# A change to a kernel

A Trainium2 kernel in raw Bass. Each change is traced through the code before it is run; then its result is given, and at the end why.

## The inputs

From the reference program:

~~~python
D_MODEL = 1024
BATCH = 1
SEQ = 256
DEPTH = 2
GRID_W = 64
CTX_LEN = 256
N_MIXERS = 2
HEAD_DIM = 64
NORM_EPS = 1e-6
ATTN_SCALE = HEAD_DIM ** -0.5
A_HEADS = 16
A_KV_HEADS = 4
A_GROUP = A_HEADS // A_KV_HEADS
A_WIDTH = A_HEADS * HEAD_DIM
A_KV_WIDTH = A_KV_HEADS * HEAD_DIM
A_IN = 2 * A_WIDTH + 2 * A_KV_WIDTH
ROPE_THETA = 10000.0
ROPE_AXIS_DIM = HEAD_DIM // 2
ROPE_HALF = ROPE_AXIS_DIM // 2
Q_BLOCK = 128
B_HEADS = 16
B_WIDTH = B_HEADS * HEAD_DIM
B_IN = 4 * B_WIDTH
WIN_R = 8
WIN_C = 16
N_A_LAYERS = (DEPTH + N_MIXERS - 1) // N_MIXERS
N_B_LAYERS = DEPTH // N_MIXERS
N_HEADS = 16
HEAD_DIM_2 = D_MODEL // N_HEADS
MOBA_BLOCK = 256
MOBA_TOPK = 3
N_BUCKETS = 32
MAX_DISTANCE = 128
D_FF = 2816
N_EXPERTS = 8
TOP_K = 2
D_FF_EXPERT = 3584
N_DENSE = (DEPTH + 1) // 2
N_MOE = DEPTH // 2
RMS_EPS = 1e-6
NEG_BIG = -1e30
_drawn_inputs = setup_inputs
def setup_inputs(seed=0):
    out = dict(first_inputs(seed))
    for name, value in second_inputs(seed + 1).items():
        if name != "x":
            out[name + "_2"] = value
    return out
def setup_inputs(seed=0):
    import zlib
    import numpy as np
    out = dict(_drawn_inputs(seed))
    spreads = {}
    factors = {'norm_g': 8.0,
     'a_q_norm_g': 4.456,
     'a_k_norm_g': 8.0,
     'b_rpb': 34.095,
     'final_norm_2': 7.937}
    for name, (base, spread) in spreads.items():
        noise = np.random.default_rng([zlib.crc32(name.encode()), seed]).standard_normal(out[name].shape)
        drawn = base * np.exp(spread * noise) if base else spread * noise
        out[name] = __import__('jax').numpy.asarray(drawn.astype(out[name].dtype))
    for name, factor in factors.items():
        out[name] = (out[name] * factor).astype(out[name].dtype)
    return out
~~~

## The kernel

This version passes the check below. Parts that the changes do not touch are left out, as marked.

~~~python
from contextlib import ExitStack
import numpy as np
import concourse.bass as bass
from concourse import mybir
ALU = mybir.AluOpType
ACT = mybir.ActivationFunctionType
AX = mybir.AxisListType
F32 = mybir.dt.float32
F32R = mybir.dt.float32r
I32 = mybir.dt.int32
U32 = mybir.dt.uint32
P = 128
# ... lines 13 to 16 left out
HEADS, HD = 16, 64
PAIRS = HEADS // 2
# ... lines 19 to 31 left out
T5W = 384
# ... lines 33 to 51 left out
def shape_constants():
# ... lines 53 to 65 left out
    keep = np.concatenate([np.eye(P), np.where(strict > 0, 0.0, NEG), near, strict], 1).astype(f)
    once = np.concatenate([cos64[0], cos64[1], sin64[0], sin64[1]], 1).astype(f)
    n = np.maximum(TOK - 1 - np.arange(T5W), 0)
# ... lines 69 to 84 left out
def build(nc, A, out):
    scratch = nc.dram_tensor("t5_rows", [HEADS, T5W], F32, kind="Internal").ap()
# ... lines 87 to 98 left out
        for cb in blocks:
# ... lines 100 to 135 left out
    columns_by_half("b_out", b_w_out)
# ... lines 137 to 156 left out
    blocks_of = {"a_in": [4] * 5, "a_out": [4] * 2, "b_in": [4] * 8, "b_out": [2] * 2, "qkv0": [4, 4, 2, 4, 4, 2],
                 "o0": [2] * 2, "qkv1": [4, 4, 2, 4, 4, 2], "o1": [2] * 2}
    group_engine, group_at = [], {}
    used_by = [None] * NS
    single = 0
    whole_units = [n for n in range(NS) if n not in {unit_at[f"mod{l}", c, half] for l, blocks in MODS for c in blocks for half in range(2)}]
    def splits_before(n):
        return sum(m < n for m in whole_units)
    def beyond(m, n):
        return whole_units[min(splits_before(m + 1) + n, len(whole_units)) - 1] + 1
    for name in ("mod0", "a_in", "a_out", "b_in", "b_out", "qkv0", "o0", "ff", "qkv1", "o1"):
        group_at[name] = len(group_engine)
        def mod_used(q, *which):
            l, blocks = MODS[q]
            for s in which:
                for half in range(2):
                    used_by[unit_at[f"mod{l}", blocks[s], half]] = ("w_used", single + 2 * which.index(s) + half + 1)
            return 2 * len(which)
        if name == "mod0":
            single = mod_used(0, 0, 1)
            continue
        if name == "ff":
            for j in range(HF):
                for kind in (1, 3):
                    group_engine.append("dve")
                    used_by[ff_at[kind, j]] = ("group_product_ready", len(group_engine))
                single += 1
                used_by[ff_at[2, j]] = ("w_used", single)
# ... lines 185 to 191 stand in the diff
            continue
        for pos, n in enumerate(blocks_of[name]):
            cb = BLOCK_ORDER[name][pos] if name in BLOCK_ORDER else pos
            if (name, pos) == ("a_in", 0):
                single += mod_used(*mods_between[name, pos])
            single += 1
            group_engine += ["dve" if name[1:] in ("_out", "0", "1") or name[:3] == "qkv" and cb < 4 else "act"] * n
            used_by[unit_at[name, cb, 0]] = ("w_used", single)
            used_by[unit_at[name, cb, 1]] = ("group_product_ready", len(group_engine))
            if (name, pos) == ("a_out", 1):
                single += mod_used(*mods_between[name, pos])
            if (name, pos) in mods_after:
                single += mod_used(*mods_after[name, pos])
            if (name, pos) == ("a_out", 1):
                single += mod_used(*mods_in_norm)
# ... lines 207 to 215 stand in the diff
            return []
        steps = [(name, pos, half, i) for pos in (2, 3, 4, 5) for half in range(2) for i in range(blocks_of[name][pos])]
        first = sum(sum(c) for c in PIECES[:j])
        if part is None:
            return steps[first:first + sum(PIECES[j])]
        first += sum(PIECES[j][:part])
        return steps[first:first + PIECES[j][part]]
    def pairs_at(j, part=None):
        parts = OUT_PAIRS.get(j, ([], [], []))
        return parts[part] if part is not None else parts[0] + parts[1] + parts[2]
    def step_unit(name, pos, half):
        return unit_at[name, BLOCK_ORDER[name][pos] if name in BLOCK_ORDER else pos, half]
    def units_ready(st, i):
        name, out = filled[st]
        done = unit_at[name, QKV_ORDER[1], 1] + 1
        for j in range(i + 1):
            for _, pos, half, k in fill(st, j):
                if k == blocks_of[name][pos] - 1:
                    done = step_unit(name, pos, half) + 1
            if (PAIRS // 2 - 1, 1) in pairs_at(j):
                done = unit_at[out, 1, 0] + 1
        return done + 3
    def units_by(st, j):
        if (PAIRS // 2 - 1, 1) in pairs_at(j, 0):
            return unit_at[filled[st][1], 1, 1] + 1
        return units_ready(st, j - 1)
# ... lines 242 to 244 left out
    B_ROUNDS = 2 * PAIRS
    B_HALF_SPLITS = [14, 15]
    def b_units_by(j, low=False):
        return at["b_out"] + 1 + sum(j >= r for r in ((4, 8, B_HALF_SPLITS[1], B_ROUNDS + 2) if low else (4, 8, 13, 16)))
# ... lines 249 to 251 left out
    with top:
# ... lines 253 to 259 left out
        bank = [top.enter_context(nc.psum_tensor(f"bank{i}", [P, 512], F32)) for i in range(8)]
# ... lines 261 to 278 left out
        eye = ident[:, 0:P]
# ... lines 280 to 287 left out
        w_hi = sb("w_hi", [P, NSPLIT, UW], F32R)
# ... lines 289 to 308 left out
        q_a = sb("q_a", [P, PAIRS, 2 * TOK], F32, lay_a)
# ... lines 310 to 320 left out
        with ExitStack() as attended_place:
            att_b_hi = sb("att_b_hi", [P, PAIRS, TOK], F32R, attended_place)
            att_b_lo = sb("att_b_lo", [P, PAIRS, 2 * TOK], F32R, attended_place)
        q_b = sb("q_b", [P, PAIRS, TOK], F32, lay_b)
        k_b = sb("k_b", [P, PAIRS, 2 * TOK], F32, lay_b)
# ... lines 326 to 330 left out
        with ExitStack() as attended_place:
            att_hi = sb("att_hi", [P, PAIRS, TOK], F32R, attended_place)
            att_lo = sb("att_lo", [P, PAIRS, TOK], F32R, attended_place)
        q_2 = sb("q_2", [P, PAIRS, TOK], F32, lay_2)
        k_2 = sb("k_2", [P, PAIRS, TOK], F32, lay_2)
        v_2 = sb("v_2", [P, TT, D], F32, lay_2)
        bias_t = sb("bias_t", [P, HEADS // 2, T5W], F32, lay_2)
# ... lines 338 to 440 left out
        def result_bank(t, last=False):
# ... lines 442 to 475 left out
        hi_ready, lo_ready, w_used = sem("w_hi_ready"), sem("w_lo_ready"), sem("w_used")
# ... lines 477 to 480 left out
        def attention_plan():
            plans = {}
            ua = []
            for p in range(PAIRS):
# ... lines 485 to 487 left out
            for p in range(PAIRS):
                for par in range(2):
                    ua.append((2 * p + par, [(t, TOK + t * P, TOK, TOK, t * TOK) for t in range(TT)], PAIRS + p))
            plans["a"] = ua
            plans["b"] = [u for u in ua if u[2] < PAIRS]
            plans["s"] = [(h, [(0, 0, 0, P, 0), (1, P, 0, TOK, P)], h // 2) for h in range(HEADS)]
# ... lines 494 to 498 left out
        def attended(part, st, p):
# ... lines 500 to 504 left out
            return ring[:, p % PAIRS, p // PAIRS * TOK:(p // PAIRS + 1) * TOK]
# ... lines 506 to 512 left out
            return (k_b if st == "b" else k_2)[par:par + HD, h // 2, k0:k0 + n]
        def value_operand(st, h, chunk):
            if st == "a":
                return v_a[:, chunk, h // 4 * HD:h // 4 * HD + HD]
            return (v_b if st == "b" else v_2)[:, chunk, h * HD:h * HD + HD]
        norm_tiles = {"n0": 4, "n1": 4, "f1": 2, "n2": 2, "n3": 2, "n4": 2, "n5": 2, "n6": 2}
        whole = ("n0", "n1", "n2", "n3", "n4")
        rooted_late = ("n2", "n3", "n4")
        signals = {"squares": norm_tiles, "mean": {st: 1 for st in norm_tiles}, "root": {st: 1 for st in norm_tiles},
                   "diag": {st: norm_tiles[st] for st in whole}}
        for role in ("transposed", "h_full", "h_hi", "h_lo"):
            signals[role] = {st: CH for st in whole}
        signals["h_full"] = {"n0": CH // 2, "n1": CH // 2}
        for role in ("root_spread", "root_kept"):
            signals[role] = {st: 1 for st in rooted_late}
        for role in ("negmax", "exp"):
            signals[role] = {st: len(plans[st]) for st in "abm"}
        for role in ("scores", "prob", "prob_turned", "prob_t", "mixed"):
            signals[role] = {st: len(plans[st]) for st in "absm"}
        for role in ("gated", "out_hi", "out_lo"):
            signals[role] = {st: plans[st][-1][2] + 1 for st in "absm"}
        stage_sem = {role: sem(role) for role in signals}
        def reached(st, role, n):
            stages = list(signals[role])
            return stage_sem[role], sum(signals[role][s] for s in stages[:stages.index(st)]) + n
# ... lines 538 to 543 stand in the diff
            return work[:, 0, :] if i % 4 == 3 else prob[:, i % 4, :]
        def prob_t_slot(u):
            return (prob_t[:, 0, :], prob_t[:, 1, :], work[:, 1, :], work[:, 3, :])[u % 4]
        def gated_half(p):
            return work[:, 2, p % 2 * TOK:(p % 2 + 1) * TOK]
        def mixed_home(p):
            return bank[(1, 2)[p % 2]][:, 0:TOK]
        def near_bias(h):
            s = h % NEAR_RING
            if s >= 4:
                return near_x[:, s - 4]
            return xs[:, TT + s // 2, s % 2 * 512:(s % 2 + 1) * 512].rearrange("p (t n) -> p t n", t=TT)
        def t5_bias(h):
            if h < HEADS // 2:
                return [(0, 0, P, bias_t[:, h, 0:P]), (1, P, TOK, bias_t[:, h, P:T5W])]
            c = TT * (h - HEADS // 2)
            return [(0, 0, P, bias_b[:, c, TOK:TOK + P]), (1, P, TOK, bias_b[:, c + 1, TOK:2 * TOK])]
        def softplus_slot(h):
            return softplus[:, h % 4, 0:T5W]
        def weight_slot(h):
            return stick[:, h % 4, 0:T5W]
        def qk_slot(j):
            return z_a[:, 4 + j % 4, :]
        def mod_bank(q):
            return bank[7 if q else 3]
# ... lines 569 to 598 left out
        def _(sp):
            def load_unit(n):
                ap, a = units[n]
                if n in norm_units:
                    sp.wait_ge(*reached("a", "gated", 2 * PAIRS))
# ... lines 604 to 624 left out
            def load_t5_bias():
                sp.wait_ge(sem("t5_rows_stored"), 16)
                for h in range(HEADS):
                    for t, c0, n, dst in t5_bias(h):
                        src = bass.AP(scratch.tensor, h * T5W + P * (1 - t), [[1, P], [1, n]])
# ... lines 630 to 667 left out
            sp.wait_ge(sem("m_bias_used"), HEADS // 2)
            for m in (2, 3):
                load_expert_unit(m, 0)
            sp.wait_ge(sem("m_bias_used"), HEADS)
# ... lines 672 to 674 left out
            sp.wait_ge(*reached("m", "mixed", HEADS))
# ... lines 676 to 698 left out
        def _(act):
            state = {"split": 0}
# ... lines 701 to 715 left out
            load(work[0:BUCKETS, 2, 0:T5W], A["onehot"], "t5_landed")
            load(work[0:BUCKETS, 3, 0:HEADS], A["rel_bias_2"], "t5_landed")
            load(qk_g[:, 0, :], bass.AP(A["a_q_norm_g"].tensor, 0, [[0, P], [1, HD]]), "qk_gain_landed")
            load(qk_g[:, 1, :], bass.AP(A["a_k_norm_g"].tensor, 0, [[0, P], [1, HD]]), "qk_gain_landed")
            def split(upto):
                while state["split"] < min(upto, NS):
                    m = state["split"]
                    state["split"] += 1
                    if m not in whole_units:
                        continue
                    act.wait_ge(*raw_landed(m))
                    if splits_before(m) >= NSPLIT:
                        wait_used(act, whole_units[splits_before(m) - NSPLIT])
                    nc.scalar.activation(w_hi[:, split_slot(m), :], raw_unit(m), ACT.Copy).then_inc(hi_ready, 1)
# ... lines 730 to 737 left out
            nc.scalar.activation(prob[0:HEADS, 0, 0:TOK], bank[7][0:HEADS, 0:TOK], ACT.Copy).then_inc(sem("t5_copied"), 1)
            act.wait_ge(sem("t5_copied"), 1)
            act.wait_ge(sem("cleared"), 5)
            act.dma_start(scratch, prob[0:HEADS, 0, 0:T5W]).then_inc(sem("t5_rows_stored"), 16)
            def keep_mod_row(q):
# ... lines 743 to 748 left out
                nc.scalar.activation(mod_row_of(q)[:], mod_bank(q)[:], ACT.Copy).then_inc(sem("mod_row_ready"), 1)
# ... lines 750 to 756 left out
            def norm(st, tiles, x_done, read_before, midway=None):
# ... lines 758 to 762 left out
                for c in range(CH):
# ... lines 764 to 778 left out
                    nc.scalar.activation(h_hi[:, c, 0:tiles * P], work[:, c % 2, 0:tiles * P], ACT.Copy).then_inc(stage_sem["h_hi"], 1)
            def late_norm(st, read_before):
# ... lines 781 to 784 left out
                for c in range(CH):
                    act.wait_ge(*reached(st, "transposed", c + 1))
                    nc.scalar.activation(h_hi[:, c, 0:TOK], late_turned(c), ACT.Copy, scale=late_gain(st, c)).then_inc(stage_sem["h_hi"], 1)
# ... lines 788 to 807 left out
            def exponentials(st, j):
                for i in (2 * j, 2 * j + 1):
                    s = bank[S_BANK[st][i % 4]]
# ... lines 811 to 817 left out
            def attention_by_two(st):
                ends, n = group_ends(st), len(plans[st])
                for j in range(n // 2 + 6):
                    if 0 < j < n // 2:
                        exponentials(st, j)
                    for u in (2 * j - 4, 2 * j - 3):
# ... lines 824 to 828 left out
                        nc.scalar.activation(prob_t_slot(u), bank[T_BANK[st][u % 2]][:], ACT.Copy).then_inc(stage_sem["prob_t"], 1)
                    u = 2 * (j - 5) + 1
                    if u in ends:
                        p = ends[u]
                        act.wait_ge(*reached(st, "gated", p + 1))
                        nc.scalar.activation(attended(0, st, p), gated_half(p), ACT.Copy).then_inc(stage_sem["out_hi"], 1)
            def exponential_b(i):
# ... lines 836 to 838 left out
                nc.scalar.activation(prob_slot(i), bank[S_BANK["b"][i % 2]][:], ACT.Exp, bias=negmax[:, i % 4, 0:1],
# ... lines 840 to 844 left out
            def attention_b(evac):
                plan = plans["b"]
                for j in range(B_ROUNDS + 3):
# ... lines 848 to 850 left out
                    for u, i in ((2 * j - 2, 2 * j), (2 * j - 1, 2 * j + 1)):
                        if 0 <= u < len(plan):
# ... lines 853 to 855 left out
                            nc.scalar.activation(prob_t_slot(u), bank[T_BANK["b"][0]][:], ACT.Copy).then_inc(stage_sem["prob_t"], 1)
# ... lines 857 to 859 left out
                    if j % 2 and 0 <= (j - 3) // 2 < PAIRS:
                        p = (j - 3) // 2
                        act.wait_ge(*reached("b", "gated", p + 1))
                        nc.scalar.activation(attended(0, "b", p), gated_half(p), ACT.Copy).then_inc(stage_sem["out_hi"], 1)
            def attention_filled(st, evac):
# ... lines 865 to 867 left out
                    for name, pos, half, i in fill(st, j, part):
                        if half and QKV_ORDER[pos] >= 4:
                            evacuate(name, pos, i, evac)
                for j in range(PAIRS + 3):
                    units_now = (2 * j, 2 * j + 1) if j < PAIRS else ()
                    evacuate_part(j - 1, 2)
                    if st == "s":
                        for i in units_now:
                            act.wait_ge(*reached("s", "scores", i + 1))
                            nc.scalar.activation(softplus_slot(i), bank[S_BANK["s"][i % 2]][:, 0:T5W], ACT.Abs).then_inc(sem("s_abs"), 1)
                        for i in units_now:
                            act.wait_ge(sem("s_abs"), i + 1)
                            nc.scalar.activation(softplus_slot(i), softplus_slot(i), ACT.Exp, scale=-1.0).then_inc(sem("s_exp_abs"), 1)
                        for i in units_now:
                            act.wait_ge(sem("s_exp_abs"), i + 1)
                            nc.scalar.activation(softplus_slot(i), softplus_slot(i), ACT.Ln, bias=1.0).then_inc(sem("s_log1p"), 1)
                    else:
                        for i in units_now:
                            if i >= 4:
                                act.wait_ge(*reached("m", "prob_turned", i - 3))
                            act.wait_ge(*reached("m", "negmax", i + 1))
                            for g, (t, q0, k0, nk, c0) in enumerate(plans["m"][i][1]):
                                last = nc.scalar.activation(prob_slot(i)[:, c0:c0 + nk], bank[S_BANK["m"][i % 2]][:, c0:c0 + nk], ACT.Exp,
                                                            bias=negmax[:, i % 4, g:g + 1], accum_out=total[:, i % 4, g:g + 1])
                            last.then_inc(stage_sem["exp"], 1)
# ... lines 893 to 906 stand in the diff
                            act.wait_ge(sem("s_log_weight"), i + 1)
                            nc.scalar.activation(weight_slot(i), weight_slot(i), ACT.Exp).then_inc(stage_sem["prob"], 1)
                    split(units_by(st, j))
            norm_squares("n0", 4, lambda t: (sem("x_landed"), 32))
            keep_mod_row(0)
            split(unit_at["a_in", 0, 0] + 1)
            def second_half():
                keep_mod_row(1)
                split(unit_at["a_in", 0, 1] + 1)
            norm("n0", 4, None, None, second_half)
            act.wait_ge(sem("t5_rows_stored"), 16)
            def evac_a(cb, i, b):
                if cb < 3:
                    j = 4 * cb + i
                    if j >= 3:
                        act.wait_ge(sem("a_qk_normed"), j - 2)
                    if cb < 2:
                        return nc.scalar.activation(prob[:, j % 3, :], b[:], ACT.Copy)
                    nc.scalar.activation(v_a[:, i, :], b[:, 256:512], ACT.Copy)
                    return nc.scalar.activation(prob[:, j % 3, 0:256], b[:, 0:256], ACT.Copy)
                return nc.scalar.activation(z_a[:, (cb - 3) * 4 + i, :], b[:], ACT.Silu)
            def mods(name, cb):
                if mods_after.get((name, cb), [0, 0])[1] == 1:
                    keep_mod_row(mods_after[name, cb][0])
            def turn_a(cb):
                mods("a_in", cb)
                if 1 <= cb <= 3:
                    for tt in range(4):
# ... lines 935 to 938 left out
                        if cb - 1 < 2:
                            last = nc.scalar.activation(q_a[:, (cb - 1) * 4:cb * 4, cols], src, ACT.Copy, scale=HD ** -0.5)
                        else:
                            last = nc.scalar.activation(k_a[:, :, cols], src, ACT.Copy)
# ... lines 943 to 956 left out
            def evac_b(cb, i, b):
                c = cb % 2 * 4 + i
                if cb < 2:
                    return nc.scalar.activation(q_b[:, c, :].rearrange("p (t n) -> p t n", t=TT), flipped(b),
                                                ACT.Copy, scale=HD ** -0.5)
                if cb < 4:
                    return nc.scalar.activation(k_b[:, c, :], b[:], ACT.Copy)
                if cb < 6:
                    return nc.scalar.activation(v_b[:, i, (cb - 4) * 512:(cb - 3) * 512], b[:], ACT.Copy)
# ... lines 966 to 973 left out
            def evac_v(st):
                def evac(cb, i, b):
                    act.wait_ge(*reached(st, "diag", TT))
                    return nc.scalar.activation(v_2[:, i, (cb - 4) * 512:(cb - 3) * 512], b[:], ACT.Copy, scale=late_root(st)[:, i:i + 1])
# ... lines 978 to 988 left out
            def copy_low(g):
# ... lines 990 to 992 left out
                for i, b in enumerate(ff_banks(g)):
                    ins = nc.scalar.activation(ff_low(g, i), b[:, TOK:2 * TOK], ACT.Copy)
                ins.then_inc(sem("ff_low_copied"), 1)
            for j in range(HF):
# ... lines 997 to 1005 left out
                nc.scalar.activation(hid_hi[:, j % 2, :], hid_f[:, j % 2, :], ACT.Copy).then_inc(sem("ff_hid_hi"), 1)
# ... lines 1007 to 1019 left out
            for n, (half, t) in enumerate(((0, 0), (0, 1), (1, 0))):
                act.wait_ge(sem("n5_turned"), n + 1)
                nc.scalar.activation(turned_token(t, half), bank[4 + 2 * t + half][:], ACT.Copy).then_inc(sem("n5_turned_kept"), 1)
            squares("n5", TT, lambda t: x_done_in("o1", t), lambda t: prob[:, 0:2, :].rearrange("p a n -> p (a n)"))
            act.wait_ge(*reached("n5", "root", 1))
            for t in range(TT):
                act.wait_ge(sem("n5_gained"), t + 1)
                nc.scalar.activation(xs[:, TT + t, :], xs[:, TT + t, :], ACT.Copy, scale=stat[:, 8 + t:9 + t]).then_inc(sem("n5_h_ready"), 1)
# ... lines 1028 to 1031 left out
            def visit(v, groups, following, picked):
# ... lines 1033 to 1044 left out
                for t in range(picked):
                    ins = nc.scalar.activation(pick_gt[:, t, :], bank[t][:, 0:TOK], ACT.Copy)
                ins.then_inc(sem("pick_gt_ready"), 1)
                act.wait_ge(x_used, v * NV + NV)
                if last:
                    nc.scalar.activation(y_row[:, 0, :], result_bank(0, True), ACT.Copy).then_inc(sem("last_y_ready_act"), 1)
                else:
                    for t in range(groups):
                        ins = nc.scalar.activation(y_row[:, t, :], result_bank(t), ACT.Copy)
# ... lines 1054 to 1065 left out
            nc.scalar.activation(xs[:, TT, :], xs[:, 0, :], ACT.Copy, scale=stat[:, 8:9]).then_inc(sem("y_done"), 1)
        @block.vector
        def _(dve):
            state = {"split": 0}
# ... lines 1070 to 1074 left out
            def split(upto):
                while state["split"] < min(upto, NS):
                    m = state["split"]
                    state["split"] += 1
                    if m not in whole_units:
                        continue
                    dve.wait_ge(hi_ready, splits_before(m + 1))
                    nc.vector.tensor_tensor(w_lo[:, split_slot(m), :], raw_unit(m),
                                            w_hi[:, split_slot(m), :].bitcast(F32), ALU.subtract).then_inc(lo_ready, 1)
                while state["split"] < NS and state["split"] not in whole_units:
                    state["split"] += 1
            def split_half(m, half):
# ... lines 1087 to 1091 left out
                if half:
                    ins.then_inc(lo_ready, 1)
                    state["split"] = m + 1
# ... lines 1095 to 1098 left out
            nc.vector.memset(prob[0:HEADS, 0, TOK:T5W], NEG).then_inc(sem("cleared"), 1)
# ... lines 1100 to 1104 left out
            nc.vector.tensor_copy(future[:, 0:P], eye)
# ... lines 1106 to 1147 left out
            def norm_diag(st, tiles):
                r = roots(st, tiles)
                for t in range(tiles):
                    nc.vector.tensor_scalar(diag[:, t, :], eye, r[:, t:t + 1], None, ALU.mult).then_inc(stage_sem["diag"], 1)
# ... lines 1152 to 1156 left out
            def late_diag(st):
                for t in range(TT):
                    nc.vector.tensor_scalar(diag[:, t, :], eye, late_root(st)[:, t:t + 1], None, ALU.mult).then_inc(stage_sem["diag"], 1)
# ... lines 1160 to 1225 left out
            def attention_by_two(st, gate, read_before):
                plan = plans[st]
                ends, n = group_ends(st), len(plan)
                for j in range(n // 2 + 7):
                    for i in (2 * j, 2 * j + 1):
# ... lines 1231 to 1233 left out
                        s = bank[S_BANK[st][i % 4]]
# ... lines 1235 to 1268 left out
            def attention_b(gate):
                plan = plans["b"]
                for j in range(B_ROUNDS + 3):
                    if j < B_ROUNDS:
                        for i in (2 * j, 2 * j + 1):
                            h, segs, _ = plan[i]
                            s = bank[S_BANK["b"][i % 2]]
# ... lines 1276 to 1285 left out
                        if j in B_HALF_SPLITS:
                            split_half(at["b_out"] + 3, B_HALF_SPLITS.index(j))
# ... lines 1288 to 1306 left out
            def attention_filled(st, gate):
# ... lines 1308 to 1311 left out
                for j in range(PAIRS + 3):
                    units_now = (2 * j, 2 * j + 1) if j < PAIRS else ()
                    p = j - 2
                    evacuate_part(j - 1, 2)
                    if st == "s" and 0 <= p < PAIRS:
# ... lines 1317 to 1321 left out
                    if st == "s":
                        for i in units_now:
                            a, s = softplus_slot(i), bank[S_BANK["s"][i % 2]]
                            dve.wait_ge(sem("s_log1p"), i + 1)
                            nc.vector.scalar_tensor_tensor(a, s[:, 0:T5W], 0.0, a, ALU.max, ALU.add).then_inc(sem("s_full_softplus"), 1)
                        for i in units_now:
                            a, o = softplus_slot(i), weight_slot(i)
                            dve.wait_ge(sem("s_full_softplus"), i + 1)
                            if i >= 4:
                                dve.wait_ge(*reached("s", "prob_turned", i - 3))
                            nc.vector.tensor_tensor_scan(o[:, P - 1::-1], ones[:, 0:P], a[:, P - 1::-1], 0.0, ALU.mult, ALU.add)
                            nc.vector.tensor_tensor_scan(o[:, T5W - 1:P - 1:-1], ones[:, 0:TOK], a[:, T5W - 1:P - 1:-1], 0.0,
                                                         ALU.mult, ALU.add).then_inc(sem("s_softplus"), 1)
                        for i in units_now:
                            o, s = weight_slot(i), bank[S_BANK["s"][i % 2]]
                            dve.wait_ge(sem("s_softplus"), i + 1)
                            nc.vector.tensor_tensor(o, s[:, 0:T5W], o, ALU.subtract).then_inc(sem("s_log_weight"), 1)
                    else:
                        for i in units_now:
                            h, segs, _ = plans["m"][i]
                            s = bank[S_BANK["m"][i % 2]]
                            dve.wait_ge(sem("t5_bias_landed"), 32 * HEADS)
                            dve.wait_ge(*reached("m", "scores", i + 1))
                            for t, c0, nk, b in t5_bias(h):
                                ins = nc.vector.tensor_tensor(s[:, c0:c0 + nk], s[:, c0:c0 + nk], b, ALU.add)
                            ins.then_inc(sem("m_bias_used"), 1)
                        for i in units_now:
                            s = bank[S_BANK["m"][i % 2]]
                            dve.wait_ge(sem("m_bias_used"), i + 1)
                            if i >= 4:
                                dve.wait_ge(*reached("m", "exp", i - 3))
# ... lines 1353 to 1358 stand in the diff
                            dve.wait_ge(*reached(st, "out_hi", p - 1))
                            dve.wait_ge(*reached(st, "out_lo", p - 1))
                        gate(p, bank[O_BANK[st][0]][:, 0:TOK], gated_half(p)).then_inc(stage_sem["gated"], 1)
                    if 0 <= p < PAIRS:
                        dve.wait_ge(*reached(st, "out_hi", p + 1))
                        dve.wait_ge(*reached(st, "gated", p + 1))
                        nc.vector.tensor_tensor(attended(1, st, p), gated_half(p), attended(0, st, p).bitcast(F32), ALU.subtract)\
                          .then_inc(stage_sem["out_lo"], 1)
                    if st == "m" and units_now:
                        u = 2 * j
                        two, segs = slice(u % 4, u % 4 + 2), plans["m"][u][1]
                        dve.wait_ge(*reached("m", "exp", u + 2))
                        then(nc.vector.reciprocal(inv[:, two, 0:len(segs)], total[:, two, 0:len(segs)]), "dve_step")
                        for i in units_now:
                            for g, (t, q0, k0, nk, c0) in enumerate(segs):
                                pr = prob_slot(i)[:, c0:c0 + nk]
                                last = nc.vector.tensor_scalar(pr, pr, inv[:, i % 4, g:g + 1], None, ALU.mult)
# ... lines 1376 to 1382 stand in the diff
                    split(at[name] + 4 if name in ("b_out", "o0", "o1") else beyond(unit_at[name, cb, 1], 1 if (name, cb) == ("a_out", 1) else 2))
                    cols = slice(cb * 512, (cb + 1) * 512)
                    for t in range(tiles):
                        g = g0 + cb * tiles + t
                        dve.wait_ge(product, g + 1)
                        x = xs[:, t, cols]
                        if (name, cb, t) == ("a_out", 1, 1):
                            add_mod_bias(4)
                            gains(1, 1)
                        if gates:
                            tmp = work[:, g % 2, :]
                            if g - g0 >= 2:
                                dve.wait_ge(sem(st + "_x_done"), g - g0 - 1)
                            ins = nc.vector.tensor_tensor(tmp, bank[g % 4][:], gate_b[:, gates(t), cols], ALU.mult)
                            ins.then_inc(emptied["dve"], 1)
                            dve.wait_ge(emptied["dve"], emptied_by(g)[1])
                            ins = nc.vector.tensor_tensor(x, x, tmp, ALU.add)
                        else:
                            ins = nc.vector.tensor_tensor(x, x, bank[g % 4][:], ALU.add)
                            ins.then_inc(emptied["dve"], 1)
                            continue
                        ins.then_inc(sem(st + "_x_done"), 1)
            nc.vector.tensor_tensor(mix_gain[:], vec_t[:, V_MIX:V_MIX + CH], vec_t[:, V_FINAL:V_FINAL + CH], ALU.mult)\
              .then_inc(sem("mix_gain_ready"), 1)
            norm_diag("n0", 4)
# ... lines 1408 to 1415 left out
            for cb in range(5):
# ... lines 1417 to 1425 left out
                for tt in range(4):
# ... lines 1427 to 1466 left out
                    split(min(state["split"] + 1, beyond(unit_at["a_in", cb, 1], 3) if tt >= TT else ahead_to))
            def gate_a(p, b, o):
                w = p // PAIRS
                return nc.vector.tensor_tensor(o, b[:, 0:TOK], z_a[:, p % PAIRS, w * TOK:(w + 1) * TOK], ALU.mult)
# ... lines 1471 to 1485 left out
            residual("b_out", "b", 2, lambda t: 0)
# ... lines 1487 to 1738 left out
        def _(pool):
# ... lines 1740 to 1759 left out
            for h in range(HEADS):
# ... lines 1761 to 1790 left out
        def _(pe):
# ... lines 1792 to 1797 left out
            nc.tensor.transpose(bank[6][:, 0:NVEC], work[0:NVEC, 0, 0:P], eye[0:NVEC, 0:NVEC]).then_inc(sem("vec_turned"), 1)
            pe.wait_ge(sem("t5_landed"), 32)
            nc.tensor.matmul(bank[7][0:HEADS, 0:T5W], work[0:BUCKETS, 3, 0:HEADS], work[0:BUCKETS, 2, 0:T5W],
# ... lines 1801 to 1845 left out
            def late_norm(st):
                for c in range(CH):
# ... lines 1848 to 1851 left out
                    for t in range(TT):
                        last = nc.tensor.transpose(late_turned(c)[:, t * P:(t + 1) * P], xs[:, t, c * P:(c + 1) * P], eye)
# ... lines 1854 to 1928 left out
                        for i, f in enumerate(forms(cb)):
                            half_group(name, cb, half, i, f, reached(st, "h_lo", CH) if st and cb == 0 and half else None)
                            if between:
                                between(cb, half, i)
                    if after:
                        after(cb)
            def mods_done(name, cb):
                if (name, cb) in mods_after:
                    mod_units(*mods_after[name, cb])
            def qkv_form(pos, i):
                return ("rows", i) if pos in (2, 5) else ("cols", i, TOK)
            def out_pair(st, p, cb):
                name = filled[st][1]
                g0, half = group_at[name], p // 4
                if p + cb == 0:
                    for g in (g0 - 1, group_at[filled[st][0]] + sum(blocks_of[filled[st][0]][:5]) - 1):
                        pe.wait_ge(emptied[emptied_by(g)[0]], emptied_by(g)[1])
                m = unit_at[name, cb, half]
                if p % 4 == 0:
                    pe.wait_ge(lo_ready, splits_before(m + 1))
                pe.wait_ge(*reached(st, "out_lo", p + 1))
                hi, lo = unit_view(w_hi, m, 4), unit_view(w_lo, m, 4)
                for t in range(TT):
                    tok = slice(t * P, (t + 1) * P)
                    ins = three(bank[(g0 + cb * TT + t) % 4][:], attended(0, st, p)[:, tok], attended(1, st, p)[:, tok], hi[:, p % 4, :], lo[:, p % 4, :],
# ... lines 1954 to 1960 stand in the diff
                return nc.tensor.matmul(bank[b][part, c0:c0 + nk], query_operand(st, h, q0)[:, part], key_operand(st, h, k0, nk),
                                        start=start, stop=stop)
            def scores_by_two(st, j):
                plan = plans[st]
                if j >= 2:
                    pe.wait_ge(*reached(st, "exp", 2 * j - 2))
                for g in range(len(plan[2 * j][1])):
                    for quarter in range(4):
                        for i in (2 * j, 2 * j + 1):
                            h, segs, _ = plan[i]
                            t, q0, k0, nk, c0 = segs[g]
                            last = score(S_BANK[st][i % 4], c0, nk, st, h, q0, k0, quarter, True, True)
                            if g + 1 == len(segs) and quarter == 3:
                                last.then_inc(stage_sem["scores"], 1)
            def attention_by_two(st):
                plan = plans[st]
                starts, n = group_starts(st), len(plan)
                for j in range(2, n // 2 + 4):
                    if j < n // 2:
                        scores_by_two(st, j)
                    if j == n // 2:
                        pe.wait_ge(*reached(st, "exp", 2 * j - 2))
                        spread_gates(0, 0)
                    if j == 2:
                        pe.wait_ge(sem("mod_ready"), 3)
                        pe.wait_ge(emptied["act"], group_at["a_out"])
                    for u in (2 * j - 4, 2 * j - 3):
# ... lines 1988 to 1992 left out
                        for k in range(4):
                            last = nc.tensor.transpose(bank[T_BANK[st][u % 2]][:, k * P:(k + 1) * P], prob_slot(u)[:, k * P:(k + 1) * P], eye)
                        last.then_inc(stage_sem["prob_turned"], 1)
                    v = 2 * j - 6
                    if 0 <= v < n:
# ... lines 1998 to 2004 left out
                        for t, chunk, c, first, end in pieces:
                            for u in (v, v + 1):
                                par = u % 2 * HD
                                last = nc.tensor.matmul(b[par:par + HD, t * P:(t + 1) * P], value_operand(st, plan[u][0], chunk),
                                                        prob_t_slot(u)[:, c:c + P], start=first, stop=end)
# ... lines 2010 to 2013 left out
            def scores_b(j):
                if j:
                    pe.wait_ge(*reached("b", "exp", 2 * j))
                for quarter in range(4):
                    for i in (2 * j, 2 * j + 1):
                        h, ((t, q0, k0, nk, c0),), _ = plans["b"][i]
                        last = score(S_BANK["b"][i % 2], 0, 512, "b", h, q0, k0, quarter, True, True)
# ... lines 2021 to 2027 left out
            def attention_b():
                plan = plans["b"]
                values = group_at["b_in"] + sum(blocks_of["b_in"][:7])
                def turn(u):
# ... lines 2032 to 2034 left out
                    for k in range(4):
                        last = nc.tensor.transpose(bank[T_BANK["b"][0]][:, k * P:(k + 1) * P], prob_slot(u)[:, k * P:(k + 1) * P], eye)
                    last.then_inc(stage_sem["prob_turned"], 1)
                for j in range(B_ROUNDS + 3):
# ... lines 2039 to 2043 left out
                    if 0 <= v < len(plan):
# ... lines 2045 to 2049 left out
                        if p == PAIRS // 2:
                            pe.wait_ge(emptied["act"], emptied_by(values + 3)[1])
                        pe.wait_ge(*reached("b", "prob_t", v + 2))
                        b = bank[O_BANK["b"][0]]
                        t, q0, k0, nk, c0 = plan[v][1][0]
                        for chunk in range(4):
                            for u in (v, v + 1):
                                par = u % 2 * HD
                                last = nc.tensor.matmul(b[par:par + HD, t * P:(t + 1) * P], value_operand("b", plan[u][0], k0 // P + chunk),
                                                        prob_t_slot(u)[:, chunk * P:(chunk + 1) * P], start=chunk == 0, stop=chunk == 3)
                                if chunk == 3:
                                    last.then_inc(stage_sem["mixed"], 1)
                    if 0 < j <= B_ROUNDS:
                        turn(2 * j - 1)
                    for half, i in B_VALUES.get(j, []):
                        half_group("b_in", 7, half, i, ("rows", i))
                    for p, cb in B_OUT.get(j, []):
                        out_pair("b", p, cb)
            def attention_filled(st):
                name = filled[st][0]
                g0 = group_at[name]
                def evacuated(blocks):
                    who, n = emptied_by(g0 + sum(blocks_of[name][:blocks]) - 1)
                    return emptied[who], n
                def pieces(j, part):
                    for piece in fill(st, j, part):
                        half_group(*piece, qkv_form(piece[1], piece[3]))
                    for p, cb in pairs_at(j, part):
# ... lines 2078 to 2088 stand in the diff
                        pe.wait_ge(*reached(st, "gated", p))
                    if p in (0, PAIRS // 2):
                        pe.wait_ge(*evacuated(3 if p == 0 else 6))
                    pe.wait_ge(*reached(st, "prob_t", 2 * p + 2))
                    b = bank[O_BANK[st][0]]
                    chunks = [(t, k0 // P + c, c0 + c * P, c == 0, c == nk // P - 1)
                              for t, q0, k0, nk, c0 in plans[st][2 * p][1] for c in range(nk // P)]
                    for n, (t, chunk, c0, first, end) in enumerate(chunks):
                        for u in (2 * p, 2 * p + 1):
                            par = u % 2 * HD
                            last = nc.tensor.matmul(b[par:par + HD, t * P:(t + 1) * P], value_operand(st, u, chunk),
                                                    prob_t_slot(u)[:, c0:c0 + P], start=first, stop=end)
                            if n + 1 == len(chunks):
                                last.then_inc(stage_sem["mixed"], 1)
                for j in range(PAIRS + 3):
                    if j in (0, PAIRS // 2):
                        pe.wait_ge(*evacuated(2 if j == 0 else 5))
                    if j < PAIRS:
                        if j:
                            pe.wait_ge(*((sem("s_log_weight"), 2 * j) if st == "s" else reached("m", "exp", 2 * j)))
                        segs = plans[st][2 * j][1]
                        for g, (t, q0, k0, nk, c0) in enumerate(segs):
                            for quarter in range(4):
                                for i in (2 * j, 2 * j + 1):
                                    last = score(S_BANK[st][i % 2], c0, nk, st, i, q0, k0, quarter, g == 0 or st == "m", st == "m")
                                    if st == "m" and g + 1 == len(segs) and quarter == 3:
                                        last.then_inc(stage_sem["scores"], 1)
                        if st == "s":
                            for i in (2 * j, 2 * j + 1):
                                last_keys = bank[S_BANK[st][i % 2]][:].rearrange("p (a n) -> p a n", a=2)[:, :, 0:P]
                                nc.tensor.matmul(last_keys, future[:, 0:P], future[:, P:2 * P].unsqueeze(1).broadcast_to([P, 2, P]),
                                                 start=False, stop=True).then_inc(stage_sem["scores"], 1)
                    if 0 <= j - 2 < PAIRS:
                        weighted_sums(j - 2)
                    pieces(j, 0)
                    if 0 < j <= PAIRS:
                        turn(2 * j - 2)
                    pieces(j, 1)
                    if 0 < j <= PAIRS:
# ... lines 2128 to 2153 left out
            def turn_qk(cb):
                if not 1 <= cb <= 3:
                    return
                for tt in range(4):
# ... lines 2158 to 2161 left out
                    for k in range(4):
                        last = nc.tensor.transpose(bank[4 + j % 3][:, k * P:(k + 1) * P], qk_slot(j)[:, k * P:(k + 1) * P], eye)
# ... lines 2164 to 2243 left out
            for half in range(2):
                who, n = emptied_by(group_at["o1"] + TT * (half + 1) - 1)
                pe.wait_ge(emptied[who], n)
                for t in range(TT):
                    for c in range(4):
                        cols = slice((4 * half + c) * P, (4 * half + c + 1) * P)
                        ins = nc.tensor.transpose(bank[4 + 2 * t + half][:, c * P:(c + 1) * P], xs[:, t, cols], eye)
# ... lines 2251 to 2278 left out
            def visit(v, groups, following, picked):
# ... lines 2280 to 2286 left out
                def turn_picks():
                    pe.wait_ge(sem("pick_g_ready"), v + 1)
                    pe.wait_ge(sem("act_s_ready"), v * 2 + 2)
                    for t in range(picked):
                        for tok in range(TT):
                            ins = nc.tensor.transpose(bank[t][:, tok * P:(tok + 1) * P], pick_g[:, tok, t * P:(t + 1) * P], eye)
# ... lines 2293 to 2374 left out
~~~

## The check

Each version is built for the chip and then run in the instruction-level simulator with its race detector on. The run must end, and the outputs must be finite and agree with the reference within bounds. A version can fail by a data race, a semaphore race, a deadlock, NaN or inf, wrong values, a read of memory that it has not written, or a refusal by the build. The simulator fills memory that was never written with NaN and refuses most reads of bytes that still belong to an earlier tile.

## Change 1, to the kernel above

~~~diff
--- before.py
+++ after.py
@@ -185,7 +185,7 @@
             continue
         if name in ("b_out", "o0", "o1"):
             for cb, n in enumerate(blocks_of[name]):
-                single += cb == 0
+                single += cb == 0 or name != "b_out"
                 used_by[unit_at[name, cb, 0]] = ("w_used", single)
                 group_engine += ["dve"] * n
                 used_by[unit_at[name, cb, 1]] = ("group_product_ready", len(group_engine))
@@ -207,9 +207,9 @@
     last_unit = {k: unit_at[k, len(v) - 1, 1] for k, v in blocks_of.items()}
     last_unit["ff"] = ff_at[2, HF - 1]
     filled = {"b": ("b_in", "b_out"), "s": ("qkv0", "o0"), "m": ("qkv1", "o1")}
-    PIECES = [(2, 1, 1), (2, 2, 2), (2, 2, 1), (2, 2, 1), (1, 1, 0), (2, 0, 0)]
-    OUT_PAIRS = {6: ([(0, 0), (0, 1)], [(1, 0), (1, 1)], [(2, 0), (2, 1)]), 7: ([(3, 0), (3, 1)], [(4, 0)], []),
-                 8: ([(5, 0)], [], []), 9: ([(4, 1), (5, 1), (6, 0), (6, 1)], [], []), 10: ([(7, 0), (7, 1)], [], [])}
+    PIECES = [(2, 1, 1), (2, 2, 2), (2, 2, 1), (2, 2, 1), (1, 1, 0), (1, 1, 0)]
+    OUT_PAIRS = {6: ([(0, 0), (0, 1)], [(1, 0), (1, 1)], [(2, 0), (2, 1)]), 7: ([(3, 0), (3, 1)], [(4, 0)], [(5, 0)]),
+                 8: ([], [], [(4, 1)]), 9: ([(5, 1), (6, 0), (6, 1)], [], []), 10: ([(7, 0), (7, 1)], [], [])}
     def fill(st, j, part=None):
         name = filled[st][0]
         if not 0 <= j < len(PIECES):
@@ -538,6 +538,8 @@
         S_BANK = {"a": [4, 5, 6, 0], "b": [4, 5], "s": [4, 5], "m": [4, 5]}
         T_BANK = {"a": [7, 3], "b": [7], "s": [7], "m": [7]}
         O_BANK = {"a": [1, 2], "b": [6], "s": [6], "m": [6]}
+        def turn_bank(st, u):
+            return bank[S_BANK[st][0] if u == HEADS - 1 else T_BANK[st][0]]
         def mixed_slot(st, p):
             return bank[O_BANK[st][p % len(O_BANK[st])]][:, 0:TOK]
         def prob_slot(i):
@@ -893,14 +895,15 @@
                     if 0 <= j - 2 < PAIRS:
                         act.wait_ge(*reached(st, "gated", j - 1))
                         nc.scalar.activation(attended(0, st, j - 2), gated_half(j - 2), ACT.Copy).then_inc(stage_sem["out_hi"], 1)
-                    split(min(units_by(st, j), state["split"] + 1))
+                    if j < PAIRS:
+                        split(min(units_by(st, j), state["split"] + 1))
                     for u in (2 * j - 2, 2 * j - 1):
                         evacuate_part(j, u % 2)
                         if 0 <= u < HEADS:
                             act.wait_ge(*reached(st, "prob_turned", u + 1))
                             if u >= 4:
                                 act.wait_ge(*reached(st, "mixed", u - 3))
-                            nc.scalar.activation(prob_t_slot(u)[:, 0:T5W], bank[T_BANK[st][0]][:, 0:T5W], ACT.Copy)\
+                            nc.scalar.activation(prob_t_slot(u)[:, 0:T5W], turn_bank(st, u)[:, 0:T5W], ACT.Copy)\
                               .then_inc(stage_sem["prob_t"], 1)
                     if st == "s":
                         for i in units_now:
@@ -1353,6 +1356,8 @@
                             for g, (t, q0, k0, nk, c0) in enumerate(plans["m"][i][1]):
                                 last = nc.vector.tensor_reduce(negmax[:, i % 4, g:g + 1], s[:, c0:c0 + nk], AX.X, ALU.max, negate=True)
                             last.then_inc(stage_sem["negmax"], 1)
+                    if st == "m" and j == PAIRS // 2 + 1:
+                        split(units_by(st, j - 1))
                     if st == "m" and 0 <= p < PAIRS:
                         dve.wait_ge(*reached(st, "mixed", 2 * p + 2))
                         if p >= 2:
@@ -1376,7 +1381,10 @@
                             last.then_inc(stage_sem["prob"], 1)
                     evacuate_part(j, 0)
                     evacuate_part(j, 1)
-                    split(units_by(st, j))
+                    if st == "m" and j == PAIRS // 2:
+                        split(min(units_by(st, j), state["split"] + 1))
+                    else:
+                        split(units_by(st, j))
             def residual(name, st, tiles, gates):
                 g0 = group_at[name]
                 for cb in range(2):
@@ -1954,7 +1962,7 @@
                                 p == 0, p == PAIRS - 1)
                     if p == PAIRS - 1:
                         ins.then_inc(product, 1)
-                if (p, cb) == (3, 1):
+                if p == 3:
                     ins.then_inc(w_used, 1)
             def score(b, c0, nk, st, h, q0, k0, quarter, start, stop):
                 part = slice(quarter * TILE, (quarter + 1) * TILE)
@@ -2078,11 +2086,11 @@
                         out_pair(st, p, cb)
                 def turn(u):
                     pe.wait_ge(*reached(st, "prob", u + 1))
-                    if u:
+                    if 0 < u < HEADS - 1:
                         pe.wait_ge(*reached(st, "prob_t", u))
                     source = weight_slot(u) if st == "s" else prob_slot(u)
                     for c in range(T5W // P):
-                        last = nc.tensor.transpose(bank[T_BANK[st][0]][:, c * P:(c + 1) * P], source[:, c * P:(c + 1) * P], eye)
+                        last = nc.tensor.transpose(turn_bank(st, u)[:, c * P:(c + 1) * P], source[:, c * P:(c + 1) * P], eye)
                     last.then_inc(stage_sem["prob_turned"], 1)
                 def weighted_sums(p):
                     if p:
~~~

### Trace

1. Hunks in order.
 - Planner, `b_out`/`o0`/`o1`: `single` now rises per `cb` for `o0` and `o1`, still once for `b_out`. This alters the `w_used` values in `used_by`.
 - `PIECES[5]` becomes (1, 1, 0). `OUT_PAIRS` moves (5,0) to round 7 part 2, (4,1) to round 8 part 2, and (5,1) leads round 9.
 - New `turn_bank`: unit 15 uses `S_BANK[st][0]`, bank 4, and the others use bank 7.
 - ACT in `attention_filled`: the first split runs only for `j < PAIRS`, and the `prob_t` copy reads `turn_bank`.
 - DVE: for "m", a split at j = 5 before gating, and a smaller split at j = 4.
 - PE `out_pair`: `w_used` is incremented for `p == 3`, formerly for `(p, cb) == (3, 1)`.
 - PE `turn`: the `prob_t` wait is skipped for u = 15, and the transpose writes `turn_bank`.

2. `PIECES`: the steps are positions 2 to 5 with 2, 4, 4, 2 groups over two halves, 24 in all. The rows sum to 4 + 6 + 5 + 5 + 2 + 2 = 24, as before. Round 5 still issues the same two steps, now split by the turn of unit 8. `units_ready` counts whole rounds, so its limits do not shift here.

3. `OUT_PAIRS`: cb 0 runs 0, 1, 2, 3, 4, 5, 6, 7 and cb 1 runs 0 to 3, then 4, 5, 6, 7. Start at p = 0 and stop at p = 7 stay at the ends. Could (5,0) in round 7 deadlock? It needs `out_lo` 6. `weighted_sums(5)` is issued at the head of round 7. DVE gates p = 5 in its own round 7, ACT copies it after `gated` 6 before that round's split, and DVE then subtracts before its final split. None of these printed waits asks for anything PE issues after (5,0).

4. (4,1) needs `lo_ready` through unit (out,1,1). Because (3,1) is in `pairs_at(7, 0)`, `units_by(st, 7)` is `unit_at[out,1,1] + 1`, so both engines are asked for that unit by the end of their round 7. Round 8 on PE can then meet it. Skipping ACT's early split for j = 8 to 10 leaves the `split(units_by(st, j))` at the end of each round.

5. Bank 4 for unit 15: its last score is unit 14, issued at j = 7. `turn(15)` is issued in round 8 after `reached(st, "prob", 16)`. For "s", the DVE subtraction for unit 14 reads bank 4, and `s_log_weight` 16 precedes the last ACT exponential. For "m", the probability scaling follows `exp` 16, so unit 14's exponential has finished reading. Dropping the `prob_t` 15 wait leaves ACT copying bank 7 while PE writes bank 4: different banks, so no collision. Later PE work on bank 4 follows `weighted_sums(7)`, which waits `prob_t` 16, the last read of bank 4. This place closes.

6. DVE's "m" splits: at j = 4 at most one unit is split, and at j = 5 `split(units_by(st, 4))` takes the remainder. ACT reaches `units_by(st, 4)` at the end of its round 4, so the `hi_ready` wait in DVE is served from an earlier ACT round.

7. Now the `w_used` count. The planner gives `o0` two increments, `o1` two and `b_out` one, since `cb == 0 or name != "b_out"` is false for `b_out` cb 1. On PE, `out_pair` serves all three stages: `attention_b` calls `out_pair("b", p, cb)`, and its name is `filled["b"][1]`, which is `b_out`. Does anything limit the new increment to "s" and "m"? The line is `if p == 3:` with no test of `st`. The `B_OUT` table is left out, but both columns need every pair p = 0 to 7 for their sums, so (3,0) and (3,1) both occur.

8. With W the count before `b_out`, the plan says W+1 after both half-0 units. The machine gives W+1 at the first p = 3 call and W+2 at the second. From there each later `w_used` value is reached one increment early. `wait_ge` cannot hang on a surplus, so the effect is lost protection. All increments come from PE matmuls, which complete in program order, so distinct engines do not compete on this semaphore.

9. Does another wait cover the loss? In "s" rounds 2 to 9, ACT waits `gated` j-1, which follows `weighted_sums(j-2)`, issued after all PE pieces of round j-1. That orders reads from earlier rounds and would hide many surplus counts. Limits based on `units_ready(st, j-1)` are thereby often covered.

10. Round 7 is different: `units_by(st, 7)` lets unit (o0,1,1) be split because (3,1) belongs to the same round. ACT's `gated` 6 proves only PE work through `weighted_sums(5)`, which precedes `pieces(7, 0)`, where (3,0) and (3,1) read `w_hi` and `w_lo` of the half-0 units.

11. `NSPLIT` and the exact unit order are left out. The `done + 3` limit fits a ring of three, and releasing both half-0 units with one count in the old plan fits half-major order. Then (o0,1,1) takes the slot of (o0,0,0). Its guard is `wait_used`, for the count planned at (3,0). With the surplus from `b_out`, the preceding increment, from a QKV half-0 unit, already meets it. ACT may then write `w_hi` through `activation(w_hi[:, split_slot(m), :], ...)` while PE still reads that slot for (3,0). DVE's `w_lo` write follows `hi_ready` and inherits the hole.

12. The same shift reaches `residual`, where `split(beyond(...))` precedes the product wait, and later stages whose units rely on `w_used`. For `b_out` itself, a unit planned for release at the second p = 3 call is released at the first.

13. Ranking: the bank change, pair order and split moves close on printed waits. The unmatched second increment in "b" is certain, and it leaves a slot overwrite unordered with PE reads. The race detector should report that ahead of any wrong value. The unseen ring depth is the remaining doubt. The forecast is a data race on the split weights.

Verdict before the run: it fails with a data race (chance of passing: 8 in 100).

### Result

The version failed with a data race.

~~~text
RaceCondition: Single-core race (core 0)
WRITE(w_hi) without proper synchronization with prior op READ(w_hi) which is PE instruction #2810, but this WRITE is only synchronized with PE instructions through #2808.
Prior Instruction I-8605 :  PE Matmult out=[dt.float32@bank0_set:[[512, 128], [1, 256]]] in=[dt.float32r@h_both_set+4096:[[8192, 128], [1, 256]], dt.float32r@w_hi_set+2048:[[6144, 128], [1, 128]]] start_tensor_calc=False stop_tensor_calc=False tile_size=(128, 128) tile_position=(0, 0) 
Current Instruction I-1748 : ACT Activation wait:S[w_used]>=41 out=[dt.float32r@w_hi_set+2048:[[6144, 128], [1, 2048]]] in=[dt.float32@raw_set:[[6144, 128], [1, 2048]], 0, 1, 0] func=ActivationFunctionType.Copy  update:S[w_hi_ready]++1
~~~

## Trying a fix

Step 7 found the surplus `b_out` increment in `out_pair`. The message shows its effect: ACT's write behind `w_used>=41` is synchronized with PE only through #2808, not the `w_hi` read #2810. Likely 41 belongs to `qkv0`'s first half-0 unit. The increment needs the planner's `b_out` exception.

~~~diff
--- before.py
+++ after.py
@@ -1963,5 +1963,5 @@
                     if p == PAIRS - 1:
                         ins.then_inc(product, 1)
-                if p == 3:
+                if p == 3 and (cb == 1 or st != "b"):
                     ins.then_inc(w_used, 1)
             def score(b, c0, nk, st, h, q0, k0, quarter, start, stop):
~~~

The machine again gives `b_out` one count, at (3,1), and gives `o0` and `o1` two, matching the planner, so later limits are no longer met early. The restored waits could expose a deadlock, but (3,0) in round 7 needs only `out_lo` 4 and units split before that round. A second fault hidden in the new bank or split order remains possible, though the printed waits appear to cover both. Chance of passing: 84 in 100.

The patched version passed the check.

The patched version passed in the simulator and was not run on a chip. The run confirms that the surplus `b_out` increment was the fault, and the patch cures it. It gives up no other part of the change. The reading of 41 as `qkv0`'s unit leans on left-out lines. "needs only `out_lo` 4" holds for the call's own waits: earlier in round 7 PE also waits for `prob_t` 12. The bank, pair and split hunks were not tested alone.

## Why change 1 failed

A wait for at least a count protects a slot only if the count cannot be reached before the reads that it guards are done. An increment that the wait did not count is safe when it is ordered after the wait, or after the increments that the wait counted. The surplus increment of `b_out` comes before the increments that later waits count on, so it stands in for one of them. Before the change `(p, cb) == (3, 1)` gave one increment in every stage, as the planner's `single += cb == 0` did. A chip can be harmed: the Trainium skill's architecture page says that the engines run in parallel and that unsynchronised access to the same memory is a real hazard.

The trace in hindsight. The forecast was right. Steps 7 and 8 decided it and hold. Step 12 is wrong about `residual`: for `b_out`, `o0` and `o1` it calls `split(at[name] + 4 ...)`, not `split(beyond(...))`, and the printed part of DVE's `split` waits for `hi_ready`, not `w_used`. Steps 10 and 11 pursued another pair than the one reported, (o0,1,1) overwriting the slot read for (3,0); the message's reader takes `h_both`, so it is a block matmul. Whether the pair of step 11 also races was not run; the patched version removes the surplus that it needs. Step 7 leaned on the left-out `B_OUT`, step 11 on a guess about unit order. The ring of three is settled by 6144 / 2048 = 3. The patched version keeps the bank, pair and split changes of steps 3 to 6.

To carry over. When a change alters the increments made by a function that several stages share, count them for every stage against the planner's count. A surplus increment lets each later threshold on that semaphore be met one increment early, and that races wherever no other wait orders the accesses.
